# A change to a kernel

A Trainium2 kernel in Tile for eight cores. Each change is traced through the code before it is run; then its result is given, and at the end why.

## The inputs

From the reference program:

~~~python
D_MODEL = 2048
BATCH = 1
SEQ = 1024
DEPTH = 1
HEAD_DIM = 64
N_HEADS_DIL = 12
DIL_PATTERNS = ((128, 1), (512, 4), (2048, 16))
DIL_BLOCK = 128
N_HEADS_GLA = 4
GLA_DK = 128
GLA_DV = 256
GLA_GATE_RANK = 16
GLA_TAU = 16.0
GLA_CHUNK = 64
N_HEADS_MEM = 4
MEM_LEN = 256
REL_BUCKETS = 32
REL_MAX_DIST = 2048
EPS = 1e-6
NEG_INF = -1e30
D_DIL = N_HEADS_DIL * HEAD_DIM
D_GLA_K = N_HEADS_GLA * GLA_DK
D_GLA_V = N_HEADS_GLA * GLA_DV
D_MEM = N_HEADS_MEM * HEAD_DIM
D_MIX = D_DIL + D_GLA_V + D_MEM
IN_SIZES = (D_DIL, D_DIL, D_DIL,
            D_GLA_K, D_GLA_K, D_GLA_V,
            GLA_GATE_RANK,
            D_MEM,
            D_MIX)
D_IN_PROJ = sum(IN_SIZES)
IN_SPLIT_IDX = tuple(int(i) for i in np.cumsum(IN_SIZES)[:-1])
kernel_name = "hybrid_dilated_gla_memory_block"
_drawn_inputs = setup_float32
def setup_float32(seed: int = 0) -> dict:
    key = jax.random.key(0)
    ks = jax.random.split(key, 12)
    nrm = lambda k, shape, s: jax.random.normal(k, shape, jnp.float32) * s
    return {
        "x": nrm(ks[0], (BATCH, SEQ, D_MODEL), 1.0),
        "mem": nrm(ks[1], (BATCH, MEM_LEN, D_MODEL), 1.0),
        "norm_pre_w": 1.0 + nrm(ks[2], (DEPTH, D_MODEL), 0.02),
        "w_in": nrm(ks[3], (DEPTH, D_MODEL, D_IN_PROJ), D_MODEL ** -0.5),
        "rel_bias": nrm(ks[4], (REL_BUCKETS, N_HEADS_DIL), 0.1),
        "w_gla_gate2": nrm(ks[5], (DEPTH, GLA_GATE_RANK, D_GLA_K), GLA_GATE_RANK ** -0.5),
        "b_gla_gate": nrm(ks[6], (DEPTH, D_GLA_K), 0.1),
        "gla_norm_w": 1.0 + nrm(ks[7], (DEPTH, GLA_DV), 0.02),
        "mem_norm_w": 1.0 + nrm(ks[8], (DEPTH, D_MODEL), 0.02),
        "w_mem_kv": nrm(ks[9], (DEPTH, D_MODEL, 2 * D_MEM), D_MODEL ** -0.5),
        "w_out": nrm(ks[10], (DEPTH, D_MIX, D_MODEL), D_MIX ** -0.5),
        "norm_post_w": 1.0 + nrm(ks[11], (DEPTH, D_MODEL), 0.02),
    }
def setup_float32(seed=0):
    import zlib
    import numpy as np
    out = dict(_drawn_inputs(seed))
    spreads = {}
    factors = {'rel_bias': 6.885, 'gla_norm_w': 4.005, 'mem_norm_w': 8.0, 'norm_post_w': 4.111}
    for name, (base, spread) in spreads.items():
        noise = np.random.default_rng([zlib.crc32(name.encode()), seed]).standard_normal(out[name].shape)
        drawn = base * np.exp(spread * noise) if base else spread * noise
        out[name] = __import__('jax').numpy.asarray(drawn.astype(out[name].dtype))
    for name, factor in factors.items():
        out[name] = (out[name] * factor).astype(out[name].dtype)
    return out
def setup_inputs():
    return {k: jnp.asarray(v).astype(jnp.bfloat16) for k, v in setup_float32(0).items()}
~~~

## The kernel

This version passes the check below. Parts that the changes do not touch are left out, as marked.

~~~python
import itertools
import math
import ml_dtypes
import numpy as np
from concourse import bass, mybir
from concourse.libnrt import (
    TRN2_NUM_CORES_PER_NODE,
    PhysicalAddress,
    get_dma_mask_from_physical,
    logical_to_physical_core_id,
)
from concourse.kernels.custom_comms.operand import DstId, remote_transfer
# ... lines 13 to 16 left out
AX = mybir.AxisListType
POOL = mybir.EngineType.Pool
EPS = 1e-6
# ... lines 20 to 60 left out
def transfer(arm, rank, mask, sem, src, dst):
    lg = arm.logical - arm.logical % 8 + rank
    base = arm.pa.phys - arm.pa.phys % TRN2_NUM_CORES_PER_NODE
    phys = logical_to_physical_core_id(lg % TRN2_NUM_CORES_PER_NODE, arm.node_id_4 & 1, trn_type="TRN2")
    pa = PhysicalAddress.from_phys(base + phys)
    assert pa.rid == arm.pa.rid, (pa, arm.pa)
    legal = get_dma_mask_from_physical(arm.pa.phys % TRN2_NUM_CORES_PER_NODE, phys)
    assert mask & ~legal == 0, (hex(mask), hex(legal))
    return remote_transfer(
        dst_ids=[DstId(rid=pa.rid, pnc=pa.pnc)],
        dma_engine_mask=mask,
        remote_sem=sem.sem,
        src=src,
        dst=dst,
    )
# ... lines 76 to 79 left out
def spread(arm, ranks):
    masks, taken = {}, 0
# ... lines 82 to 86 left out
        masks[k] = sum(1 << e for e in mine)
        taken |= masks[k]
    return masks
class Plan:
    def __init__(self, banks):
        self.steps, self.banks, self.ahead = {}, banks, 0.0
    def add(self, name, eng, cost, fn, needs=(), bank=None, frees=None, idle=False):
        assert name not in self.steps
        for n in needs:
            assert n in self.steps, (name, n)
        self.steps[name] = dict(name=name, eng=eng, cost=cost, fn=fn, needs=list(needs), bank=bank, frees=frees, idle=idle, ahead=self.ahead)
    def run(self, busy):
# ... lines 99 to 106 left out
        while left:
# ... lines 108 to 122 left out
            _, n, t = best
# ... lines 124 to 137 left out
def kernel(tc, ins, outs):
    nc = tc.nc
    out = outs[0]
    V, S, T, G = nc.vector, nc.scalar, nc.tensor, nc.gpsimd
    x, mem, w_in, w_out, w_mem = (ins[k] for k in ("x", "mem", "w_in", "w_out", "w_mem_kv"))
    pid = nc.sync.partition_id()
# ... lines 144 to 165 left out
    ):
        def acc(name, shape=(128, 512), dt=F32):
            return accp.tile(list(shape), dt, name=name, tag="acc")
        turn = itertools.count()
        def tmp(shape, dt, name, bank=None):
            return tmpp.tile(shape, dt, name=name, tag=f"tmp{next(turn) % 5 if bank is None else bank}")
# ... lines 172 to 175 left out
        ident = sb.tile([128, 128], BF16, name="ident")
# ... lines 177 to 194 left out
        xr = [sb.tile([128, 2048], BF16, name=f"xr{t}", tag="row", bufs=4) for t in range(4)]
# ... lines 196 to 214 left out
        eps = sb.tile([128, 1], F32, name="eps")
# ... lines 216 to 243 left out
        G.memset(rbx[:], 1.0)
# ... lines 245 to 247 left out
        def bias_tiles():
            V.tensor_copy(out=rbx[0:32, :, :], in_=rb[:].unsqueeze(2).to_broadcast([32, 3, 32]))
            for pt_ in range(2):
                bp = tmp([96, 384], F32, f"bp{pt_}")
                T.matmul(bp[:], rbx[:].rearrange("q h r -> q (h r)"), tab[:, 384 * pt_ : 384 * pt_ + 384], start=True, stop=True)
                if pt_ == 1:
                    S.copy(out=bsrc[:, pt_, :], in_=bp[:])
# ... lines 255 to 260 left out
            for c in range(4):
                pr = slice(32 * c, 32 * c + 32)
# ... lines 263 to 269 left out
        d(out=rt[:], in_=rt_d[ds(pid, 1), :, :].rearrange("o q c -> (o q) c"))
        g2w = sb.tile([16, 128], BF16, name="g2w")
        gd(out=g2w[:], in_=ins["w_gla_gate2"][0])
        mr = sb.tile([128, 2048], BF16, name="mr", tag="row", bufs=4)
# ... lines 274 to 278 left out
        def stats_tiles(tag):
            ss = sb.tile([128, 4], F32, name=f"ss_{tag}")
            ja = sb.tile([128, 1024], BF16, name=f"ja_{tag}", tag="PT", bufs=2)
            jv = sb.tile([128, 1024], BF16, name=f"jv_{tag}", tag="PT", bufs=2)
            rstds[tag] = sb.tile([128, 2], F32, name=f"rstd_{tag}")
            return ss, ja, jv, rstds[tag]
        def square_v(jv, row, ss, c, lo, hi):
            V.tensor_tensor_reduce(
                out=jv[:, 0 : hi - lo], in0=row[:, lo:hi], in1=row[:, lo:hi], scale=1.0, scalar=0.0,
                op0=ALU.mult, op1=ALU.add, accum_out=ss[:, c : c + 1],
            )
        def square_s(ja, row, ss, c, lo, hi):
            S.activation(out=ja[:, 0 : hi - lo], in_=row[:, lo:hi], func=AF.Square, accum_out=ss[:, c : c + 1])
        def rsqrt(rstd, ss):
            S.activation(out=rstd[:, 1:2], in_=ss[:, 0:1], func=AF.Ln, scale=1.0 / 2048, bias=rstd[:, 0:1])
            S.activation(out=rstd[:, 1:2], in_=rstd[:, 1:2], func=AF.Exp, scale=-0.5)
        def rest_of(rstd, ss):
            V.tensor_scalar(out=rstd[:, 0:1], in0=ss[:, 1:2], scalar1=1.0 / 2048, scalar2=EPS, op0=ALU.mult, op1=ALU.add)
        def stats(row, tag):
            ss, ja, jv, rstd = stats_tiles(tag)
            square_s(ja, row, ss, 0, 0, 1024)
            square_v(jv, row, ss, 1, 1024, 2048)
            rest_of(rstd, ss)
            rsqrt(rstd, ss)
        def stats_first(row, tag):
            ss, ja, jv, rstd = stats_tiles(tag)
            for h0 in (0, 1024):
                square_s(ja[:, h0 // 2 : h0 // 2 + 512], row, ss, h0 // 512, h0, h0 + 512)
                square_v(jv[:, h0 // 2 : h0 // 2 + 512], row, ss, h0 // 512 + 1, h0 + 512, h0 + 1024)
            V.tensor_reduce(out=ss[:, 0:1], in_=ss[:], axis=AX.X, op=ALU.add)
            S.activation(out=rstd[:, 1:2], in_=ss[:, 0:1], func=AF.Ln, scale=1.0 / 2048, bias=eps[:])
            S.activation(out=rstd[:, 1:2], in_=rstd[:, 1:2], func=AF.Exp, scale=-0.5)
        def scale(row, tag):
            rstd = rstds[tag]
            for c0 in (0, 1024):
                V.tensor_scalar(
                    out=row[:, c0 : c0 + 1024], in0=row[:, c0 : c0 + 1024], scalar1=rstd[:, 1:2], scalar2=None, op0=ALU.mult
# ... lines 316 to 318 left out
        def xtile(t):
            ts_ = slice(128 * t, 128 * t + 128)
            for g in range(2):
                pt = xps[t] = tmp([128, 8, 128], BF16, f"xtp{t}{g}")
                for i in range(8):
                    k = 8 * g + i
                    T.transpose(pt[:, i, :], xr[t][:, 128 * k : 128 * k + 128], ident[:])
                if g == 0:
                    for q in (0, 4):
                        V.tensor_tensor(
                            out=xT[:, q : q + 4, ts_], in0=pt[:, q : q + 4, :],
                            in1=nwb[:, q : q + 4].unsqueeze(2).to_broadcast([128, 4, 128]), op=ALU.mult,
                        )
        def xrest(t):
            for i in range(8):
                S.activation(
                    out=xT[:, 8 + i, 128 * t : 128 * t + 128], in_=xps[t][:, i, :], func=AF.Copy, scale=npre[:, 8 + i : 9 + i]
# ... lines 336 to 341 left out
        HP = (slice(64, 128), slice(0, 64), slice(64, 128), slice(0, 64))
        NHP = (slice(0, 64), slice(64, 128), slice(0, 64), slice(64, 128))
        for h in range(4):
            G.memset(qz[h][NHP[h], :], 0.0)
            if h < 3:
                G.memset(qb[h][NHP[h], :], 0.0)
        krz = sb.tile([128, 2, 4, 128], BF16, name="krz")
        G.memset(krz[64:128, 0], 0.0)
        G.memset(krz[0:64, 1], 0.0)
# ... lines 351 to 356 left out
        def mm(o, l, r, k):
            T.matmul(o, l, r, start=(k == 0), stop=(k == 15))
        def full(W_, c0, name):
            ps = acc(name)
# ... lines 361 to 364 left out
        def job(W_, c0, name, done):
            ps = []
            def step(k):
                if k == 0:
                    ps.append(acc(name))
# ... lines 370 to 373 left out
        def later(n, fn):
            due.append([n, fn])
# ... lines 376 to 381 left out
        def fill(n):
            for _ in range(n):
# ... lines 384 to 391 left out
        on = [sb.tile([128, 512], BF16, name=f"on{i}") for i in range(2)]
        vbs = {}
        def vpart(t, k0, k1, c0=0, c1=448):
            if t not in vbs:
                vbs[t] = acc(f"v{t}")
            for k in range(k0, k1):
                T.matmul(
                    vbs[t][:, c0:c1], xT[:, k, 128 * t : 128 * t + 128], Wv[:, k, c0:c1],
                    start=(k == 0 and c0 == 0), stop=(k == 15 and c1 == 448), skip_group_check=True,
                )
        def vout(t):
            vb = vbs[t]
            V.tensor_copy(out=vrow[:, t, 64:192], in_=vb[:, 256:384])
            V.tensor_copy(out=vrow[:, t, 320:384], in_=vb[:, 384:448])
            last = S.copy(out=gv[:, t, :], in_=vb[:, 0:256])
            d(out=vph[32 * t : 32 * t + 32, :, 64:192], in_=vrow[:, t, 64:192])
            d(out=vph[32 * t : 32 * t + 32, :, 320:384], in_=vrow[:, t, 320:384])
            return last
        states = sb.tile([128, 8, 256], BF16, name="states")
        e1 = tc.collective(
            replica_groups=[list(range(8))],
            shared_outs=[rk12[:], rk0[:], rvph[:], rvl[:], rst[:], rmkv[:]],
            sems=4,
            alternate_barrier_sems=True,
        )
        cc = e1.__enter__()
        def pair_send(sem, items):
            for arm in tc.SwitchCoreId([POOL], n=128):
                mate = (arm.logical % 8) ^ 1
                cc.remote_dma_fused([transfer(arm, mate, m, cc.sems[sem], a, b) for m, a, b in items])
            cc.wait_inc(cc.sems[sem], 16, acquire=[b for _, _, b in items])
        ENG = {mybir.EngineType.PE, mybir.EngineType.DVE, mybir.EngineType.Activation, mybir.EngineType.Pool}
        order = tc.manual_schedule(engines=ENG)
        order.__enter__()
        warm = sb.tile([128, 512], BF16, name="warm", tag="th", bufs=2)
        V.memset(warm[:], 0.5)
        wp = tmp([128, 512], F32, "wp")
        def warm_up(n):
            for _ in range(n):
                T.matmul(wp[:], warm[:, 0:128], warm[:], start=True, stop=True)
        warm_up(11)
        stats_first(xr[0], "x0")
        scale(xr[0], "x0")
        pre_columns()
        ss1, ja1, jv1, rstd1 = stats_tiles("x1")
# ... lines 437 to 443 stand in the diff
        xrest(0)
        vpart(0, 0, 8, 0, 256)
        vpart(0, 0, 8, 256, 448)
        xtile(1)
        stats(xr[2], "x2")
        xrest(1)
        scale(xr[2], "x2")
        vpart(1, 0, 8)
        vpart(0, 8, 16, 0, 256)
        xtile(2)
        vpart(0, 8, 16, 256, 448)
        stats(xr[3], "x3")
        xrest(2)
        vout(0)
        scale(xr[3], "x3")
        vpart(1, 8, 16)
        vout(1)
        vpart(2, 0, 8)
        xtile(3)
        xrest(3)
        columns()
        vpart(2, 8, 16)
        vout(2)
        vpart(3, 0, 8)
        bias_tiles()
        vpart(3, 8, 16)
        v_copy = vout(3)
        stats(mr, "m0")
        scale(mr, "m0")
        wo = sb.tile([128, 16, 512], BF16, name="wo", tag="w16")
        memT = sb.tile([128, 16, 128], BF16, name="memT", tag="row", bufs=4)
        def gf(name):
            return sb.tile([128, 512], F32, name=name, tag="gf", bufs=4)
        def keys0(ps):
            S.copy(out=kglr[:], in_=ps[:])
        def keys12(ps):
            nonlocal key_copy
# ... lines 481 to 491 left out
        def held(after=None, **kw):
            ld = d(**kw)
            tc.add_manual_dep(
                ld.ins, (after or key_copy).ins.name,
                mybir.DependencyInfo(mybir.DependencyClass.Sync, mybir.DependencyReason.DATA),
                reason="keys first",
            )
        for k0 in (0, 8):
            ks = slice(k0, k0 + 8)
# ... lines 501 to 503 left out
        def mem_rows(g):
            pt = tmp([128, 8, 128], BF16, f"mtp{g}")
            for i in range(8):
                k = 8 * g + i
                T.transpose(pt[:, i, :], mr[:, 128 * k : 128 * k + 128], ident[:])
            V.tensor_tensor(
                out=memT[:, 8 * g : 8 * g + 8, :], in0=pt[:], in1=mwb[:, 8 * g : 8 * g + 8].unsqueeze(2).to_broadcast([128, 8, 128]), op=ALU.mult
# ... lines 511 to 513 left out
        zp = tmp([128, 512], F32, "zp")
        T.matmul(zp[:], g2w[:], kglr[0:16, :], start=True, stop=True)
        az, la = gf("az"), gf("la")
        S.activation(out=az[:], in_=zp[:], func=AF.Abs, bias=bg)
        V.tensor_scalar(out=la[:], in0=zp[:], scalar1=bg, scalar2=0.0, op0=ALU.add, op1=ALU.min)
        fill(3)
        S.activation(out=az[:], in_=az[:], func=AF.Exp, scale=-1.0)
        S.activation(out=az[:], in_=az[:], func=AF.Ln, bias=1.0)
        mem_rows(0)
        fill(3)
        V.tensor_tensor(out=la[:], in0=la[:], in1=az[:], op=ALU.subtract)
        cb, cf = gf("cb"), gf("cf")
        mem_rows(1)
        V.tensor_tensor_scan(out=cb[:], data0=reset[:], data1=la[:], initial=0.0, op0=ALU.mult, op1=ALU.add)
# ... lines 528 to 531 left out
        wpost = sb.tile([128, 512], BF16, name="wpost")
        held(out=wpost[:], in_=ins["norm_post_w"][0:1, ds(512 * p, 512)].to_broadcast([128, 512]))
        V.tensor_tensor_scan(out=cf[:], data0=onesm[:], data1=la[:], initial=0.0, op0=ALU.mult, op1=ALU.add)
        eb, enb, ef = (sb.tile([128, 512], BF16, name=n) for n in ("eb", "enb", "ef"))
        dec = sb.tile([128, 8], F32, name="dec")
        S.activation(out=enb[:], in_=cb[:], func=AF.Exp, scale=-1.0 / 16)
        S.activation(out=eb[:], in_=cb[:], func=AF.Exp, scale=1.0 / 16)
        S.activation(out=dec[:], in_=cb[:, 63:512:64], func=AF.Exp, scale=1.0 / 16)
        S.activation(out=ef[:], in_=cf[:], func=AF.Exp, scale=1.0 / 16)
        bias1m = sb.tile([128, 3, 256], F32, name="bias1m")
        G.tensor_copy(out=bias1m[:, :, 128:256], in_=bias1[:, :, 128:256])
        V.tensor_scalar(out=bias1m[:, :, 0:128], in0=bias1[:, :, 0:128], scalar1=rt[:, 1:2], scalar2=None, op0=ALU.add)
        V.tensor_scalar(out=bias23[:, :, 0:128], in0=bias23[:, :, 0:128], scalar1=rt[:, 1:2], scalar2=None, op0=ALU.add)
        while jobs or due:
            fill(1)
        for j in range(4):
            pj = (p, 3 - (p + 2) % 4, (p + 2) % 4, 3 - p)[j]
            cols = ds(512 * p, 512)
            held(out=wo[:, 4 * j, :], in_=w_out[0, ds(192 * pj + 64, 128), cols])
            held(out=wo[0:64, 4 * j + 1, :], in_=w_out[0, ds(1792 + 64 * pj, 64), cols])
            held(out=wo[64:128, 4 * j + 1, :], in_=w_out[0, ds(192 * pj, 64), cols])
            held(out=wo[:, 4 * j + 2 : 4 * j + 4, :], in_=w_out[0, ds(768 + 256 * pj, 256), cols].rearrange("(i q) c -> q i c", q=128))
        xres = sb.tile([128, 4, 512], BF16, name="xres", tag="row", bufs=4)
        held(out=xres[:], in_=x[0].rearrange("(t q) c -> q t c", q=128)[:, :, ds(512 * p, 512)])
        plan = Plan(range(5))
        add = plan.add
        t_ = {}
        def bank_tile(name, shape, dt, fn):
            def go_(bank):
                t_[name] = tmp(shape, dt, name, bank)
# ... lines 562 to 564 left out
        def project(name, W_, c0, evac, cols=None, shared=False):
            w = cols or slice(0, 512)
            n = w.stop - w.start
            for k in range(0, 16, 1 if n == 512 else 2):
                def step(k=k):
                    if k == 0 and not shared:
                        t_[name] = acc(name, (128, n))
# ... lines 572 to 574 left out
                if shared and k == 0:
                    add(f"{name}_{k}", "PE", 0.263, bank_tile(name, [128, n], F32, lambda _, step=step: step()), needs, bank=name, idle=True)
                else:
                    add(f"{name}_{k}", "PE", 0.263, step, needs, idle=True)
                fills.append(f"{name}_{k}")
            evac(fills[-1])
        def q_evac(h, bank, prev):
            add(f"qz{h}", "ACT", 0.48, lambda: S.activation(out=qz[h][HP[h], :], in_=t_[bank][HP[h], :], func=AF.Copy, scale=0.125), prev)
# ... lines 583 to 587 left out
        def ev_t2(last):
            q_evac(0, "t2", [last])
            q_evac(3, "t2", [last])
            evacs.append(["qz0", "qz3"])
        def ev_gq(last):
            add("qt", "DVE", 0.6, lambda: V.scalar_tensor_tensor(out=qt[:], in0=t_["gq"][:], scalar=dks, in1=eb[:], op0=ALU.mult, op1=ALU.mult), [last])
            add("qf", "DVE", 0.6, lambda: V.scalar_tensor_tensor(out=qf[:], in0=t_["gq"][:], scalar=dks, in1=ef[:], op0=ALU.mult, op1=ALU.mult), [last])
            evacs.append(["qt", "qf"])
        def ev_t0(last):
            q_evac(1, "t0", [last])
            q_evac(2, "t0", [last])
            evacs.append(["qz1", "qz2"])
        def ev_gk(last):
            add("kt", "DVE", 0.6, lambda: V.tensor_tensor(out=kt[:], in0=t_["gk"][:], in1=enb[:], op=ALU.mult), [last])
            evacs.append(["kt"])
        for q in range(4):
# ... lines 604 to 606 left out
            if q == 0:
                add("mkv0", "PE", 0.28, bank_tile("mkv", [128, 128], F32, lambda _, first=mkv_: first()), bank="mkv")
# ... lines 609 to 611 left out
        add("sendm", "POOL", 0.3, lambda: pair_send(3, [(0xFFFF, mkvs[:], rmkv[:])]), ["mkvs"])
        add("wirem", "LINK", 14.0, lambda: None, ["sendm"])
        def mvp_(t):
            T.transpose(t[:, 0, :], mkvs[64:128, :], ident[64:128, 64:128])
            T.transpose(t[:, 1, :], rmkv[64:128, :], ident[64:128, 64:128])
        add("mvp", "PE", 0.15, bank_tile("mvp", [128, 2, 64], BF16, mvp_), ["wirem"], bank="mvp")
        add("mvx", "DVE", 0.2, lambda: V.tensor_copy(out=mvx[:, :, 0:64], in_=t_["mvp"][:]), ["mvp"], frees="mvp")
        evacs += [[], [], []]
        project("gk", Wqk, 0, ev_gk)
        def kr_(t):
            for i in range(4):
                T.transpose(t[:, 128 * i : 128 * i + 128], kt[:, 128 * i : 128 * i + 128], ident[:])
        add("krp", "PE", 0.27, bank_tile("krp", [128, 512], BF16, kr_), ["kt"], bank="krp")
        add("kz0", "ACT", 0.45, lambda: S.copy(out=krz[0:64, 0].rearrange("q a b -> q (a b)"), in_=t_["krp"][0:64, :]), ["krp"])
        add("kz1", "ACT", 0.45, lambda: S.copy(out=krz[64:128, 1].rearrange("q a b -> q (a b)"), in_=t_["krp"][64:128, :]), ["krp", "kz0"], frees="krp")
        tns = {}
        for n in range(8):
            t, hf = divmod(n, 2)
            if hf == 0:
                def up_(u, t=t):
                    for i in range(2):
                        T.matmul(u[:, i, :], krz[:, i, t, :], gv[:, t, :], start=True, stop=True, skip_group_check=True)
                add(f"u{t}", "PE", 0.27, bank_tile(f"u{t}", [128, 2, 256], F32, up_), ["kz0", "kz1"], bank=f"u{t}")
            def tn_(n=n, t=t, hf=hf):
                tn = tns[n] = sb.tile([128, 256], F32, name=f"tn{n}", tag=f"tn{n % 3}")
                u = t_[f"u{t}"][:, hf, :]
                if n == 0:
                    V.tensor_copy(out=tn[:], in_=u)
                else:
                    V.scalar_tensor_tensor(out=tn[:], in0=tns[n - 1][:], scalar=dec[:, n - 1 : n], in1=u, op0=ALU.mult, op1=ALU.add)
            add(f"tn{n}", "DVE", 0.4, tn_, [f"u{t}"] + ([f"tn{n - 1}"] if n else []) + ([f"st{n - 3}"] if n > 2 else []), frees=f"u{t}" if hf else None)
            add(f"st{n}", "ACT", 0.4, lambda n=n: S.activation(out=states[:, n, :], in_=tns[n][:], func=AF.Copy, scale=dec[:, n : n + 1]), [f"tn{n}"])
        def send_states():
            pair_send(2, [(0xFFFF, states[:, 7, :], rst[:])])
            e1.__exit__(None, None, None)
        add("sends", "POOL", 0.3, send_states, ["st7", "sendm"])
        rr = sb.tile([128, 2, 3, 2, 512], BF16, name="rr", tag="st")
        rd, rg = rr[:, 0], rr[:, 1]
        ssr = sb.tile([128, 24], F32, name="ssr")
        e2 = sent = None
        def enter():
            nonlocal e2, cc, sent
# ... lines 654 to 660 stand in the diff
        def quad_send(sem, src, dst, acquire):
            for arm in tc.SwitchCoreId([POOL], n=512):
                me = arm.logical % 8
                peers = {j: 2 * ((me // 2) ^ j) + me % 2 for j in (1, 2, 3)}
                masks = spread(arm, peers.values())
                cc.remote_dma_fused([
                    transfer(arm, k, masks[k], cc.sems[sem], src, dst(j)) for j, k in peers.items()
                ], local_sem=sent)
                cc.wait_inc(sent, sum(bin(m).count("1") for m in masks.values()), acquire_for_writing=[src])
            cc.wait_inc(cc.sems[sem], 16, acquire=acquire)
        project("t2", Wq, 0, ev_t2)
        project("gq", Wqk, 128, ev_gq)
        project("t0", Wq, 128, ev_t0)
        def finish(name, bank, olo, mi, val, slot, before=()):
            ov, dv = slice(olo, olo + 64), slice(64 - olo, 128 - olo)
            def ln():
                t_["rd" + name] = sb.tile([128, 512], F32, name=f"rd_{name}", tag="rden" + slot)
                S.activation(out=t_["rd" + name][ov, :], in_=t_[bank][dv, :], func=AF.Ln)
            rd_ = lambda: t_["rd" + name][ov, :]
            add("rl" + name, "ACT", 0.48, ln, [val, *before])
            add("re" + name, "ACT", 0.52, lambda: S.activation(out=rd_(), in_=rd_(), func=AF.Exp, scale=-1.0), ["rl" + name])
            add("on" + name, "DVE", 0.6, lambda: V.tensor_tensor(out=on[mi][ov, :], in0=t_[bank][ov, :], in1=rd_(), op=ALU.mult), ["re" + name], frees=bank)
        def head(h):
            kh, rkh = (kglr, rk0) if h == 0 else (k12, rk12)
            L = M = Mn = J = P = PT = None
            reds = []
            for pi, pair in enumerate(((1, 2), (3, 0), (4, 5), (6, 7))):
                bank = f"lp{h}{pi}"
                def logits(lpp, pair=pair):
                    for i, u in enumerate(pair):
                        lp = lpp[:, i, :]
                        if u < 4:
                            lw = qb[h][:, 128 * u : 128 * u + 128]
                            if u == 0:
                                T.matmul(lp[:, 0:128], lw, rkh[:, 384:512], start=True, stop=True, skip_group_check=True)
                                T.matmul(lp[:, 128:256], lw, kh[:, 0:128], start=True, stop=True, skip_group_check=True)
                            else:
                                T.matmul(lp, lw, kh[:, 128 * u - 128 : 128 * u + 128], start=True, stop=True, skip_group_check=True)
                        else:
                            c = u - 4
                            lw = ph(qz[h], c)
                            T.matmul(lp[:, 0:128], lw, ph(rkh, c), start=True, stop=True, skip_group_check=True)
                            T.matmul(lp[:, 128:256], lw, ph(kh, c), start=True, stop=True, skip_group_check=True)
                add(bank, "PE", 0.22, bank_tile(bank, [128, 2, 256], F32, logits), [f"qb{h}" if pi < 2 else f"qz{h}"], bank=bank)
                for i, u in enumerate(pair):
                    def red(i=i, u=u, bank=bank):
                        nonlocal L, M
                        if L is None:
                            L = sb.tile([128, 8, 256], F32, name=f"L{h}", tag=f"A{h % 2}")
                            M = sb.tile([128, 8], F32, name=f"M{h}", tag="M", bufs=3)
                        bt = bias23[:, h, :] if u > 3 else (bias1m if u == 0 else bias1)[:, h, :]
                        V.tensor_tensor_reduce(
                            out=L[:, u, :], in0=t_[bank][:, i, :], in1=bt, scale=1.0, scalar=-3e38,
                            op0=ALU.add, op1=ALU.max, accum_out=M[:, u : u + 1],
                        )
                    before = [f"P{h - 2}{k}" for k in range(8)] if h > 1 else []
                    add(f"r{h}{u}", "DVE", 0.345, red, [bank] + before, frees=bank if i else None)
                    reds.append(f"r{h}{u}")
            def maxima():
                nonlocal Mn
                Mn = sb.tile([128, 8], BF16, name=f"Mn{h}", tag="Mn", bufs=3)
                V.tensor_scalar(out=Mn[:], in0=M[:], scalar1=-1.0, scalar2=None, op0=ALU.mult)
            def exchange(mp):
                for b in range(4):
                    T.matmul(mp[:, b, :], selt[:, b, :], Mn[:], start=True, stop=True, skip_group_check=True)
            def joint():
                nonlocal J
                J = sb.tile([128, 8], F32, name=f"J{h}", tag="J", bufs=3)
                mp = t_[f"mp{h}"]
                for c in range(4):
                    cs = slice(32 * c, 32 * c + 32)
# ... lines 732 to 736 left out
            for u in range(8):
                def expo(u=u):
                    nonlocal P
                    if P is None:
                        P = sb.tile([128, 8, 256], BF16, name=f"P{h}", tag=f"P{h % 2}")
                    S.activation(out=P[:, u, :], in_=L[:, u, :], func=AF.Exp, bias=J[:, u : u + 1])
                add(f"P{h}{u}", "ACT", 0.4, expo, [f"J{h}"] + ([f"w{h - 2}{g}" for g in range(2)] if h > 1 else []))
            for g in range(2):
                def turned(pp, g=g):
                    for i in range(4):
                        for s_ in range(2):
                            T.transpose(pp[:, i, s_, :], P[:, 4 * g + i, 128 * s_ : 128 * s_ + 128], ident[:])
                def keep(g=g):
                    nonlocal PT
# ... lines 751 to 753 left out
                add(f"w{h}{g}", "PE", 0.53, bank_tile(f"w{h}{g}", [128, 4, 2, 128], BF16, turned), [f"P{h}{4 * g + i}" for i in range(4)], bank=f"w{h}{g}")
                add(f"pt{h}{g}", "DVE", 0.6, keep, [f"w{h}{g}"] + ([f"val{h - 2}"] if h > 1 else []), frees=f"w{h}{g}")
            def values(ob):
                hv = slice(128 * h, 128 * h + 128)
                for u in (1, 2, 3, 0, 4, 5, 6, 7):
# ... lines 759 to 765 left out
                    for s_ in range(2):
                        T.matmul(
                            od, vs[s_], PT[:, u, s_, :],
                            start=(u == 1 and s_ == 0), stop=(u == 7 and s_ == 1),
                            skip_group_check=True,
# ... lines 771 to 776 left out
        Pm = sb.tile([128, 4, 256], BF16, name="Pm", tag="PT", bufs=2)
        PTm = sb.tile([128, 4, 2, 128], BF16, name="PTm", tag="PT", bufs=2)
        for g in range(2):
            def mlog(lp, g=g):
                for i in range(2):
                    t = 2 * g + i
                    for c, keys in enumerate((mkvs, rmkv)):
                        T.matmul(
                            lp[:, i, 128 * c : 128 * c + 128], qz[3][:, 128 * t : 128 * t + 128], keys[:],
                            start=True, stop=True, skip_group_check=True,
                        )
            def mmax(g=g):
                t_[f"nm{g}"] = sb.tile([128, 2], F32, name=f"nm{g}", tag="nm", bufs=4)
                V.tensor_reduce(out=t_[f"nm{g}"][:], in_=t_[f"lm{g}"][:], axis=AX.X, op=ALU.max, negate=True)
            add(f"lm{g}", "PE", 0.22, bank_tile(f"lm{g}", [128, 2, 256], F32, mlog), ["qz3", "wirem"], bank=f"lm{g}")
            add(f"nm{g}", "DVE", 0.6, mmax, [f"lm{g}"])
            for i in range(2):
                add(f"Pm{2 * g + i}", "ACT", 0.36, lambda g=g, i=i: S.activation(
                    out=Pm[:, 2 * g + i, :], in_=t_[f"lm{g}"][:, i, :], func=AF.Exp, bias=t_[f"nm{g}"][:, i : i + 1]
                ), [f"nm{g}"] + ([f"Pm{2 * g}"] if i else []), frees=f"lm{g}" if i else None)
        def mturn(pp):
            for t in range(4):
                for s_ in range(2):
                    T.transpose(pp[:, t, s_, :], Pm[:, t, 128 * s_ : 128 * s_ + 128], ident[:])
        def mval(ob):
            for s_ in range(2):
                T.matmul(ob[:].rearrange("q (a b) -> q a b", b=128), mvx[:, s_, :], PTm[:, :, s_, :], start=(s_ == 0), stop=(s_ == 1))
# ... lines 804 to 807 left out
        def scores(ap_):
            for t in range(4):
                sl = slice(128 * t, 128 * t + 128)
                T.matmul(ap_[:, sl], kt[:, sl], qt[:, sl], start=True, stop=True, skip_group_check=True)
        at = sb.tile([128, 512], BF16, name="at")
        add("ap", "PE", 0.27, bank_tile("ap", [128, 512], F32, scores), ["qt"], bank="ap")
        add("at", "DVE", 0.6, lambda: V.tensor_tensor(
            out=at[:].rearrange("q (t c) -> q t c", t=4), in0=t_["ap"][:].rearrange("q (t c) -> q t c", t=4), in1=cmask, op=ALU.mult,
        ), ["ap"], frees="ap")
        sq = {}
        def square_tile(i):
            sq[i] = sb.tile([128, 512], BF16, name=f"sq{i}", tag="th", bufs=2)
            return sq[i][:]
        gn = [sb.tile([128, 512], BF16, name=f"gn{i}", tag=("eb", "enb")[i]) for i in range(2)]
        for i in range(2):
            def outs_(g_, i=i):
                dv = slice(128 * i, 128 * i + 128)
                for t in range(4):
                    sl = slice(128 * t, 128 * t + 128)
                    T.matmul(g_[:, sl], gv[:, t, dv], at[:, sl], start=(t == 0), stop=False, skip_group_check=True)
                for n in range(1, 8):
                    sl = slice(64 * n, 64 * n + 64)
                    T.matmul(g_[:, sl], states[:, n - 1, dv], qt[:, sl], start=False, stop=False, skip_group_check=True)
                T.matmul(g_[:], rstm[:, dv], qf[:], start=False, stop=True, skip_group_check=True)
            add(f"go{i}", "PE", 0.77, bank_tile(f"go{i}", [128, 512], F32, outs_), ["at", "rstm", "qf", "st6"], bank=f"go{i}")
        def rounded():
            t_["gob"] = sb.tile([128, 512], BF16, name="gob", tag="PT", bufs=2)
            V.tensor_copy(out=t_["gob"][:], in_=t_["go0"][:])
        add("gob", "DVE", 0.6, rounded, ["go0", "ppm"])
        add("sq0", "DVE", 0.33, lambda: V.tensor_tensor(out=square_tile(0), in0=t_["gob"][:], in1=t_["gob"][:], op=ALU.mult), ["gob"])
        add("sq1", "ACT", 0.48, lambda: S.activation(out=square_tile(1), in_=t_["go1"][:], func=AF.Square), ["go1"])
        def sums(ssp):
            T.matmul(ssp[:], onesm[:, 0:128], sq[0][:], start=True, stop=True)
        add("sqs", "DVE", 0.33, lambda: V.tensor_tensor(out=sq[0][:], in0=sq[0][:], in1=sq[1][:], op=ALU.add), ["sq0", "sq1"])
        add("ssp", "PE", 0.27, bank_tile("ssp", [128, 512], F32, sums), ["sqs"], bank="ssp")
        grs = gf("grs")
        add("gr0", "ACT", 0.57, lambda: S.activation(out=grs[:], in_=t_["ssp"][:], func=AF.Ln, scale=1.0 / 256, bias=eps[:]), ["ssp"], frees="ssp")
        add("gr1", "ACT", 0.52, lambda: S.activation(out=grs[:], in_=grs[:], func=AF.Exp, scale=-0.5), ["gr0"])
        for i in range(2):
            add(f"gn{i}", "DVE", 0.67, lambda i=i: V.scalar_tensor_tensor(
                out=gn[i][:], in0=t_[f"go{i}"][:], scalar=gnw[:, i : i + 1], in1=grs[:], op0=ALU.mult, op1=ALU.mult
# ... lines 849 to 857 left out
        th_ = [gf("th23"), gf("th01")]
        N_ = 0.06 + 256 / 950
        A_ = 0.06 + 256 / 1100
        def gate(i, hf, other, ready, dst, land, sem):
            name = f"gp{i}{hf}"
            cols = slice(256 * hf, 256 * hf + 256)
            src = dst[:, cols]
            g = lambda: gate_tile(i, 0)[:, cols]
            b = lambda: gate_tile(i, 1)[:, cols]
            e = th_[i < 2][:, 256 * (i % 2) : 256 * (i % 2) + 256]
            def ev(last):
                if hf == 0:
                    add(f"g{name}", "DVE", N_, lambda: V.tensor_scalar(out=g(), in0=t_[name][:], scalar1=-60.0, scalar2=None, op0=ALU.max), [last])
                    add(f"e{name}", "ACT", A_, lambda: S.activation(out=e, in_=g(), func=AF.Exp, scale=-1.0), [f"g{name}"])
                    add(f"l{name}", "ACT", A_, lambda: S.activation(out=e, in_=e, func=AF.Ln, bias=1.0), [f"e{name}"])
                    add(f"b{name}", "ACT", A_, lambda: S.activation(out=b(), in_=e, func=AF.Exp, scale=-1.0), [f"l{name}"])
                    add(f"o{name}", "DVE", 0.2, lambda: V.tensor_tensor(out=g(), in0=g(), in1=other[:, cols], op=ALU.mult), [f"e{name}"] + ready)
                    add(f"m{name}", "DVE", 0.2, lambda: V.tensor_tensor(out=src, in0=b(), in1=g(), op=ALU.mult), [f"b{name}", f"o{name}"])
                    evacs.append([f"g{name}"])
                else:
                    add(f"b{name}", "ACT", A_, lambda: S.activation(out=b(), in_=t_[name][:], func=AF.Tanh, scale=0.5), [last, "tanh"])
                    add(f"g{name}", "DVE", N_, lambda: V.scalar_tensor_tensor(out=g(), in0=t_[name][:], scalar=0.5, in1=other[:, cols], op0=ALU.mult, op1=ALU.mult), [last, f"b{name}"] + ready, frees=name if i > 1 else None)
                    add(f"m{name}", "DVE", N_, lambda: V.scalar_tensor_tensor(out=src, in0=b(), scalar=1.0, in1=g(), op0=ALU.add, op1=ALU.mult), [f"b{name}", f"g{name}"])
                    if i < 2:
                        evacs.append([f"g{name}", f"b{name}"])
                add(f"send{name}", "POOL", 0.3, lambda: quad_send(sem, src, lambda j: land[:, j - 1, cols], [land[:, :, cols]]), [f"m{name}", "enter"])
                add(f"wire{name}", "WIRE", 4.0 if hf == 0 else 2.0, lambda: None, [f"send{name}"])
            return ev
        for hf in range(2):
            rows = slice(256 * hf, 256 * hf + 256)
            if hf == 1:
                add("tanh", "ACT", 1.3, lambda: S.preload_act_table_set("exp_and_others"), [f"bgp{i}0" for i in range(4)] + ["rem", "reh0", "reh1", "reh2"])
            for i, c0 in ((2, 320), (3, 448), (1, 0), (0, 128)):
                other, ready, dst, land = {
                    2: (gn[0], ["gn0"], mg[:, 0, :], rg[:, :, 0, :]),
                    3: (gn[1], ["gn1"], mg[:, 1, :], rg[:, :, 1, :]),
                    1: (on[1], ["onm", "onh0"], md[:, 1, :], rd[:, :, 1, :]),
                    0: (on[0], ["onh1", "onh2"], md[:, 0, :], rd[:, :, 0, :]),
                }[i]
                project(f"gp{i}{hf}", Wg, c0, gate(i, hf, other, ready, dst, land, 4 * hf + i), rows, shared=hf == 1 and i > 1)
        plan.run({"DVE": 1.5, "ACT": 2.0})
        S.preload_act_table_set("natural_log_exp_and_others")
        ys = [acc(f"y{t}") for t in range(3)]
        yss = sb.tile([128, 5], F32, name="yss")
        yb = sb.tile([128, 4], F32, name="yb")
        yr = sb.tile([128, 4], F32, name="yr")
        yw = {}
# ... lines 905 to 942 stand in the diff
            V.tensor_tensor(out=yw[t][:], in0=ys[t][:], in1=wpost[:], op=ALU.mult)
        def part(t, idx, first=False, last=False):
# ... lines 945 to 966 stand in the diff
            part(t, MB)
            part(t, DA, last=True)
# ... lines 969 to 1004 stand in the diff
~~~

## The check

Each version is built for the chip and then run in the instruction-level simulator with its race detector on. The run must end, and the outputs must be finite and agree with the reference within bounds. A version can fail by a data race, a semaphore race, a deadlock, NaN or inf, wrong values, a read of memory that it has not written, or a refusal by the build. The simulator fills memory that was never written with NaN and refuses most reads of bytes that still belong to an earlier tile. Tile gives a tile its slot at its first write; tiles of one tag take their slots in the order in which the code first writes them, while other ready work may be reordered; a deadlock over slots is found when the kernel is built. The race detector takes semaphore waits and drains, with what follows from them, as order. Queue order serves between TensorE's matmuls and transposes, except in the row-tile case below; on another engine it does not order a compute instruction's write after an earlier compute instruction's read, whatever the distance. It also counts as data races, when nothing orders them, two engines on one PSUM bank and 32-partition quadrant, reads included; two matmuls from different row tiles of one tiling mode into one bank and quadrant; and two Pool instructions in which different Q7 cores both read or both write the same 16 partitions, the cores being counted from each operand's start partition. A wait on an engine's compute instruction covers its earlier compute instructions. Most reads of SBUF or PSUM bytes last written under another tensor's name are refused, padding included.

## Change 1, to the kernel above

~~~diff
--- before.py
+++ after.py
@@ -437,7 +437,7 @@
         square_s(ja1, xr[1], ss1, 0, 0, 1024)
         square_s(jv1, xr[1], ss1, 1, 1024, 2048)
         xtile(0)
-        warm_up(4)
+        warm_up(2)
         rest_of(rstd1, ss1)
         rsqrt(rstd1, ss1)
         scale(xr[1], "x1")
@@ -654,7 +654,11 @@
             e2 = tc.collective(replica_groups=[list(range(8))], shared_outs=[rr[:], ssr[:, 0:3]], sems=10, alternate_barrier_sems=True)
             cc = e2.__enter__()
             sent = cc.sems[8]
+        fin3 = [sb.tile([128, 4, 516], BF16, name=f"fin3{r}", tag="row", bufs=4) for r in range(2)]
+        x31 = sb.tile([128, 4, 512], BF16, name="x31", tag="row", bufs=4)
         add("enter", "POOL", 0.3, enter, ["sends"])
+        for i, z in enumerate((*fin3, x31)):
+            add(f"zero{i}", "POOL", 2.0, lambda z=z: G.memset(z[:], 0.0), ["enter"])
         add("rst", "WIRE", 2.3, lambda: None, ["sends"])
         rstm = sb.tile([128, 256], BF16, name="rstm")
         add("rstm", "DVE", 0.2, lambda: V.tensor_scalar(out=rstm[:], in0=rst[:], scalar1=rt[:, 0:1], scalar2=None, op0=ALU.mult), ["rst"])
@@ -905,38 +909,38 @@
         def yk(y, t, j, i, first=False, last=False, cols=slice(0, 512)):
             src = (md if i < 2 else mg)[:, i % 2, :] if j == 0 else (rd if i < 2 else rg)[:, j - 1, i % 2, :]
             T.matmul(y[:], src[:, 128 * t : 128 * t + 128], wo[:, 4 * j + i, cols], start=first, stop=last)
-        def put(t, cols, last):
-            n = cols.stop - cols.start
+        snd3 = sb.tile([128, 516], BF16, name="snd3")
+        sums3 = snd3[:, 512:516].bitcast(F32)
+        def put(sem, src, dst, acquire, count, senders=range(8), last=False, wait=True):
             for arm in tc.SwitchCoreId([POOL], n=512):
                 me = arm.logical % 8
                 pp_, r = divmod(me, 2)
                 if me == 0:
-                    if last:
-                        cc.wait_inc(cc.sems[4 + t], 56 * (512 // n), acquire=[fin[0][t][:, 512:2048], fin[1][t]])
+                    if wait:
+                        cc.wait_inc(cc.sems[sem], count, acquire=acquire)
+                    continue
+                if me not in senders:
                     continue
                 lm = legal_mask(arm, 0)
                 taken = [e for e in range(16) if lm >> e & 1][(8 * (pp_ % 2) if bin(lm).count("1") == 16 else 0):][:8]
                 mask = sum(1 << e for e in taken)
-                at0 = 512 * pp_ + cols.start
-                cc.remote_dma_fused([
-                    transfer(arm, 0, mask, cc.sems[4 + t], xres[:, t, cols], fin[r][t][:, at0 : at0 + n])
-                ], local_sem=sent)
-                cc.wait_inc(sent, 8, acquire_for_writing=[xres[:, t, cols]], block_collective=(t == 3 and last))
+                cc.remote_dma_fused([transfer(arm, 0, mask, cc.sems[sem], src, dst(pp_, r))], local_sem=sent)
+                cc.wait_inc(sent, 8, acquire_for_writing=[src], block_collective=last)
         def norm_send(t):
             tr = sb.tile([128, 1], F32, name=f"tr{t}", tag="nm", bufs=4)
-            V.tensor_reduce(out=tr[:], in_=ssr[:, 6 * t : 6 * t + (6 if t == 3 else 3)], axis=AX.X, op=ALU.add)
+            V.tensor_reduce(out=tr[:], in_=ssr[:, 6 * t : 6 * t + 3], axis=AX.X, op=ALU.add)
             S.activation(out=yr[:, t : t + 1], in_=tr[:], func=AF.Ln, scale=1.0 / 2048, bias=yb[:, t : t + 1])
             S.activation(out=yr[:, t : t + 1], in_=yr[:, t : t + 1], func=AF.Exp, scale=-0.5)
-            for cols in (slice(0, 256), slice(256, 512)) if t == 3 else (slice(0, 512),):
-                V.scalar_tensor_tensor(
-                    out=xres[:, t, cols], in0=yw[t][:, cols], scalar=yr[:, t : t + 1], in1=xres[:, t, cols], op0=ALU.mult, op1=ALU.add
-                )
-                put(t, cols, cols.stop == 512)
-        def square_rows(t, src, c, w):
+            V.scalar_tensor_tensor(
+                out=xres[:, t, :], in0=yw[t][:], scalar=yr[:, t : t + 1], in1=xres[:, t, :], op0=ALU.mult, op1=ALU.add
+            )
+            put(4 + t, xres[:, t, :], lambda q, r: fin[r][t][:, 512 * q : 512 * q + 512], [fin[0][t][:, 512:2048], fin[1][t]], 56)
+        def square_rows(c, src, w, to):
             jk = sb.tile([128, 512], BF16, name=f"jk{c}", tag="th", bufs=2)
-            return S.activation(out=jk[:, 0:w], in_=src, func=AF.Square, accum_out=yss[:, c : c + 1])
+            return S.activation(out=jk[:, 0:w], in_=src, func=AF.Square, accum_out=to)
+        row_sums = {}
         def finish_rows(t):
-            square_rows(t, ys[t][:], t, 512)
+            row_sums[t] = square_rows(t, ys[t][:], 512, yss[:, t : t + 1])
             quad_send(t or 9, yss[:, t : t + 1], lambda j: ssr[:, 6 * t + j - 1 : 6 * t + j], [ssr[:, 6 * t : 6 * t + 3]])
             V.tensor_scalar(out=yb[:, t : t + 1], in0=yss[:, t : t + 1], scalar1=1.0 / 2048, scalar2=EPS, op0=ALU.mult, op1=ALU.add)
             yw[t] = gf(f"yw{t}")
@@ -945,22 +949,52 @@
             n = [(j, i) for j in range(4) for i in idx]
             for q, (j, i) in enumerate(n):
                 yk(ys[t], t, j, i, first=first and q == 0, last=last and q == len(n) - 1)
-        last_sum = None
         def last_rows():
-            nonlocal last_sum
-            yw[3] = gf("yw3")
             for hf in range(2):
                 cols = slice(256 * hf, 256 * hf + 256)
                 y = acc(f"y3{hf}", (128, 256))
                 n = [(j, i) for i in GL + MB + DA for j in range(4)]
                 for q, (j, i) in enumerate(n):
                     yk(y, 3, j, i, first=q == 0, last=q == 15, cols=cols)
-                last_sum = square_rows(3, y[:], 3 + hf, 256)
-                if hf == 1:
-                    quad_send(3, yss[:, 3:5], lambda j: ssr[:, 16 + 2 * j : 18 + 2 * j], [ssr[:, 18:24]])
-                    V.tensor_reduce(out=yb[:, 3:4], in_=yss[:, 3:5], axis=AX.X, op=ALU.add)
-                    V.tensor_scalar(out=yb[:, 3:4], in0=yb[:, 3:4], scalar1=1.0 / 2048, scalar2=EPS, op0=ALU.mult, op1=ALU.add)
-                V.tensor_tensor(out=yw[3][:, cols], in0=y[:], in1=wpost[:, cols], op=ALU.mult)
+                square_rows(3 + hf, y[:], 256, sums3[:, hf : hf + 1])
+                V.tensor_tensor(out=snd3[:, cols], in0=y[:], in1=wpost[:, cols], op=ALU.mult)
+                piece = slice(256 * hf, 256 * hf + 256 + 4 * hf)
+                put(7, snd3[:, piece], lambda q, r: fin3[r][:, q, piece], [fin3[0][:, 1:4], fin3[1][:]], 112, last=hf == 1, wait=hf == 1)
+        def finish_last():
+            blocks = []
+            for n in range(8):
+                r, q = divmod(n, 4)
+                blk = tmp([128, 512], F32, f"blk{n}", n) if n < 5 else acc(f"blk{n}")
+                xb = x30[:, 512 * q : 512 * q + 512] if r == 0 else x31[:, q, :]
+                T.matmul(blk[:], ident[:], xb, start=True, stop=False, skip_group_check=True)
+                blocks.append(blk)
+            q3 = sb.tile([128, 4], F32, name="q3")
+            V.tensor_reduce(out=q3[:, 2:3], in_=sums3, axis=AX.X, op=ALU.add)
+            V.tensor_scalar(out=q3[:, 2:3], in0=q3[:, 2:3], scalar1=1.0 / 2048, scalar2=EPS, op0=ALU.mult, op1=ALU.add)
+            for r in range(2):
+                V.tensor_reduce(out=q3[:, r : r + 1], in_=fin3[r][:, 1 - r : 4, 512:516].bitcast(F32), axis=AX.XY, op=ALU.add)
+            for r in range(2):
+                S.activation(out=q3[:, r : r + 1], in_=q3[:, r : r + 1], func=AF.Ln, scale=1.0 / 2048, bias=eps[:] if r else q3[:, 2:3])
+            S.activation(out=q3[:, 0:2], in_=q3[:, 0:2], func=AF.Exp, scale=-0.5)
+            dg = []
+            for r in range(2):
+                dg.append(sb.tile([128, 128], BF16, name=f"dg{r}"))
+                V.tensor_scalar(out=dg[r][:], in0=ident[:], scalar1=q3[:, r : r + 1], scalar2=None, op0=ALU.mult)
+            for n in range(8):
+                r, q = divmod(n, 4)
+                yb_ = snd3[:, 0:512] if n == 0 else fin3[r][:, q, 0:512]
+                T.matmul(blocks[n][:], dg[r][:], yb_, start=False, stop=True, skip_group_check=True)
+            for n in range(8):
+                r, q = divmod(n, 4)
+                o = o3[r][:, 512 * q : 512 * q + 512]
+                if n % 2:
+                    V.tensor_copy(out=o, in_=blocks[n][:])
+                else:
+                    S.copy(out=o, in_=blocks[n][:])
+        def part(t, idx, first=False, last=False):
+            n = [(j, i) for j in range(4) for i in idx]
+            for q, (j, i) in enumerate(n):
+                yk(ys[t], t, j, i, first=first and q == 0, last=last and q == len(n) - 1)
         GL, MB, DA = (2, 3), (1,), (0,)
         for t in range(3):
             part(t, GL, first=True)
@@ -969,36 +1003,43 @@
             finish_rows(t)
             if t == 0:
                 e2.__exit__(None, None, None)
-                fin3 = [sb.tile([128, 2048], BF16, name=f"fin3{r}", tag="row", bufs=4) for r in range(2)]
                 f0, f1 = (sb.tile([128, 2, 2048], BF16, name=f"fin{t}", tag=f"A{t}") for t in range(2))
                 f2 = sb.tile([128, 2, 2048], BF16, name="fin2", tag="Wqk")
-                fin = [[f0[:, r], f1[:, r], f2[:, r], fin3[r][:]] for r in range(2)]
+                fin = [[f0[:, r], f1[:, r], f2[:, r]] for r in range(2)]
                 e3 = tc.collective(
                     replica_groups=[list(range(8))],
-                    shared_outs=[ssr[:, 3:24], f0[:], f1[:], f2[:], fin3[0][:], fin3[1][:]],
+                    shared_outs=[ssr[:, 3:24], f0[:], f1[:], f2[:], fin3[0][:], fin3[1][:], x31[:]],
                     sems=9,
                     alternate_barrier_sems=True,
                 )
                 cc = e3.__enter__()
                 sent = cc.sems[8]
+                put(3, xres[:, 3, :], lambda q, r: x31[:, q, :], [x31[:]], 32, senders=(1, 3, 5, 7))
+                x30 = sb.tile([128, 2048], BF16, name="x30", tag="PTh0")
+                d(out=x30[:], in_=x[0, 384:512, :])
+                o3 = [sb.tile([128, 2048], BF16, name=f"o3{r}", tag=f"P{r}") for r in range(2)]
             norm_send(t)
         last_rows()
-        norm_send(3)
+        finish_last()
         order.__exit__(None, None, None)
         e3.__exit__(None, None, None)
         stores = tc.manual_schedule(engines={mybir.EngineType.SP})
         stores.__enter__()
-        for t in range(4):
+        for t in range(3):
             with tc.If(pid == 0):
                 d(out=out[0, 128 * t : 128 * t + 128, 0:512], in_=xres[:, t, :])
                 for r in range(2):
                     for c in range(2):
                         r0, c0 = 512 * r + 128 * t + 64 * c, 512 * (1 - r)
                         ld = d(out=out[0, r0 : r0 + 64, c0:2048], in_=fin[r][t][64 * c : 64 * c + 64, c0:2048])
-                        if t == 1:
+                        if t == 0 and r == 1:
                             tc.add_manual_dep(
-                                ld.ins, last_sum.ins.name,
+                                ld.ins, row_sums[2].ins.name,
                                 mybir.DependencyInfo(mybir.DependencyClass.Sync, mybir.DependencyReason.DATA),
-                                reason="the last sums first",
+                                reason="the sums first",
                             )
+        with tc.If(pid == 0):
+            for r in range(2):
+                for c in range(2):
+                    d(out=out[0, 512 * r + 384 : 512 * r + 512, 1024 * c : 1024 * c + 1024], in_=o3[r][:, 1024 * c : 1024 * c + 1024])
         stores.__exit__(None, None, None)
~~~

### Trace

1. Diff in order.
- `warm_up(4)` becomes `warm_up(2)`, on PSUM tile `wp`.
- `fin3` (two tiles, [128,4,516]) and `x31` move into tag "row"; three Pool `memset` steps follow "enter".
- `put` becomes general in semaphore, source, destination, count and senders; `snd3` [128,516] holds a product and two fp32 sums.
- `norm_send` loses its t == 3 branch, and `square_rows` takes its accumulator target.
- `last_rows` sends unnormalised halves on semaphore 7.
- `finish_last` builds eight PSUM blocks and fills `o3`.
- e3 gains `x31`, a put on semaphore 3, `x30` in "PTh0" and `o3` in "P0"/"P1".
- Stores run for t in 0..2, then `o3`; the manual dependency moves.

2. Warm-up. Both counts write `wp` with start and stop true, and the printed lines never read it. Only timing changes.

3. Tag "row", four slots. First writes run xr0..xr3, mr, Wm, memT, xres, fin3[0], fin3[1], x31. Can the last three find slots while xres is live? xr0..xr3 and mr are dead after the transposes. memT is read by the mkv projection, and the zero steps need "enter", which needs "sends", "sendm" and "mkvs". By then memT's readers are issued. Live at the end are xres, two fin3 and x31: exactly four. The slot grows from 4096 to 4128 bytes, 128 bytes in all; `snd3`, `dg` and `q3` add under 2 KiB. The space total cannot be formed from the printed lines, and the growth is small.

4. The memsets. Each covers the whole tile from partition 0, so each Q7 core keeps its own 16 partitions. SBUF is legal for Pool. Could a peer's remote write land before the memset? Peers write only inside e3, whose `shared_outs` names `fin3` and `x31`. Entering e3 therefore follows these writes, and its ready exchange precedes peers' sends. Cores other than 0 read zeros later, not NaN.

5. Semaphores in e3, nine of them, indices 0..8. `quad_send` uses 1 and 2 there (`t or 9` gives 9 only for t = 0, in e2 with ten). Row puts use 4, 5, 6; `x31` uses 3; the last tile uses 7; `sent` is 8. No index is doubled.
Counts: semaphore 4 gets 7 senders × 8 engines = 56. Semaphore 3 gets 4 × 8 = 32. Semaphore 7 gets 7 × 8 × 2 = 112, with one wait at hf = 1 for the full total, so a partial sum of two DMAs in flight cannot satisfy it.

6. Deadlock on Pool? Core 0 waits for 32 on semaphore 3 right after e3 opens; odd cores send `xres[:, 3]` there, needing only the loaded xres. Core 0 then waits for 56 on semaphore 4, for which the other cores need only sums already exchanged in e2. The later rounds repeat this. Senders wait only on local `sent` for 8. At hf = 0 core 0's arm simply continues. No cycle appears.

7. The sent pieces. hf = 0 sends columns 0:256; hf = 1 sends 256:516, which includes both sums. `sums3` starts at byte 1024 and is 4-byte aligned, a bitcast of the same tile, so the name remains `snd3`. In `fin3` a q row is 1032 bytes, also a multiple of 4. The second half writes columns 256:516 while the first DMA reads 0:256: disjoint. Nothing rewrites `snd3`.

8. Row sums. Core 2q+r lands in `fin3[r][:, q]`. For r = 0 on core 0 the reduce takes q = 1..3, six values, and the bias carries core 0's own two sums/2048 + EPS. For r = 1 it takes q = 0..3, eight values, with `eps` as bias. Each total covers 2048 columns. The wait acquires `fin3[0][:, 1:4]` and all of `fin3[1]`, exactly the parts read; block 0 reads `snd3`. On other cores Ln receives at least 1e-6, so it stays finite.

9. PSUM blocks. Blocks 0..4 use tags tmp0..tmp4; blocks 5..7 use "acc". Suppose three acc buffers, as three live `ys` suggest: y30 and y31 follow ys[0] and ys[1], block 5 follows ys[2], block 6 follows y30 and block 7 follows y31. Their readers, the square and the multiply, are issued earlier and need no block. Does one block's start=True spoil another? The Trainium skill's PSUM page confines that clearing to the output's 2 KiB bank, and each [128,512] fp32 block fills one bank. The ident matmul sets the bits, and the `dg` matmul adds to it.

10. Values. A block is x + rstd·(y·wpost). `x30` loads rows 384:512 of the core's local input; the xres view shows each core holds 512 rows, so core 0's are the r = 0 half. `x31[:, q]` comes from cores 2q+1 with their column slices. Rounding `dg` and `snd3` to bf16 adds roughly 0.2 to 0.4 percent to one term, next to a bf16 output. The exact bound is not printed, a residual doubt.

11. New SBUF users. `x30` takes 4096 bytes in "PTh0"; the line naming that tag's other users is left out. Its load comes after the plan, so earlier readers are issued. `o3` is 4096 bytes, as is a P tile; the P tiles are read only by plan steps. The eight copies fill both o3 tiles in disjoint 512-column parts, DVE on odd blocks and ACT on even ones, from separate banks. Scalar operands are fp32 columns; matmul operands are bf16 in SBUF.

12. Stores. Tiles t = 0..2 read xres and fin, acquired by semaphores 4, 5, 6; o3 is read through its own dependencies. `row_sums[2]` is the returned activation, issued before the store, and depends on no store, so the moved edge closes no cycle. The output rows 384:512 and 896:1024 are written once. The repeated `part` is identical.

13. Weighing. The riskiest new access is the read of `fin3` on every core; the whole-tile memsets and the 112 wait with its acquire list cover it. Rounding and unseen tag lines are the remaining doubts. The forecast is that the version will pass.

Verdict before the run: it passes the check (chance of passing: 77 in 100).

### Result

The version produced NaN or inf.

~~~text
concourse.bass_interp.WorkerFailure: Worker process crashed during simulation: 4 (exit code 1), 8 (exit code 1)
Worker 4 raised bass_rust.NonfiniteError: snd3_10075 has 3 nan elements, 0.009014423076923078%
(The other workers' errors are in this exception's `raised`, and on stderr.)
~~~

## Trying a fix

The message reports 3 NaN among elements of snd3. 3 divided by 0.009014423076923078% is 33280 = 128 x 260, the size of the bf16 slice 256:516 that the second `put(7, ...)` sends. Its last four columns are no bf16 numbers: `sums3` bitcasts them to two fp32 sums. The low half of a finite fp32 is arbitrary, and a bf16 whose eight exponent bits are all ones is not finite, about 1 in 256 patterns; each core sends 256 such halves. The change's `snd3` tile of 516 bf16 columns set this off. The transfer needs an fp32 element type, under which the sums are themselves and a pair of finite bf16 products is a finite fp32. `fin3` has the same layout and is given the same type. Typing both tiles keeps the single message and its counts.

~~~diff
--- before.py
+++ after.py
@@ -655,5 +655,5 @@
             cc = e2.__enter__()
             sent = cc.sems[8]
-        fin3 = [sb.tile([128, 4, 516], BF16, name=f"fin3{r}", tag="row", bufs=4) for r in range(2)]
+        fin3 = [sb.tile([128, 4, 258], F32, name=f"fin3{r}", tag="row", bufs=4) for r in range(2)]
         x31 = sb.tile([128, 4, 512], BF16, name="x31", tag="row", bufs=4)
         add("enter", "POOL", 0.3, enter, ["sends"])
@@ -910,6 +910,6 @@
             src = (md if i < 2 else mg)[:, i % 2, :] if j == 0 else (rd if i < 2 else rg)[:, j - 1, i % 2, :]
             T.matmul(y[:], src[:, 128 * t : 128 * t + 128], wo[:, 4 * j + i, cols], start=first, stop=last)
-        snd3 = sb.tile([128, 516], BF16, name="snd3")
-        sums3 = snd3[:, 512:516].bitcast(F32)
+        snd3 = sb.tile([128, 258], F32, name="snd3")
+        sums3 = snd3[:, 256:258]
         def put(sem, src, dst, acquire, count, senders=range(8), last=False, wait=True):
             for arm in tc.SwitchCoreId([POOL], n=512):
@@ -958,6 +958,6 @@
                     yk(y, 3, j, i, first=q == 0, last=q == 15, cols=cols)
                 square_rows(3 + hf, y[:], 256, sums3[:, hf : hf + 1])
-                V.tensor_tensor(out=snd3[:, cols], in0=y[:], in1=wpost[:, cols], op=ALU.mult)
-                piece = slice(256 * hf, 256 * hf + 256 + 4 * hf)
+                V.tensor_tensor(out=snd3[:, 128 * hf : 128 * hf + 128].bitcast(BF16), in0=y[:], in1=wpost[:, cols], op=ALU.mult)
+                piece = slice(128 * hf, 128 * hf + 128 + 2 * hf)
                 put(7, snd3[:, piece], lambda q, r: fin3[r][:, q, piece], [fin3[0][:, 1:4], fin3[1][:]], 112, last=hf == 1, wait=hf == 1)
         def finish_last():
@@ -973,5 +973,5 @@
             V.tensor_scalar(out=q3[:, 2:3], in0=q3[:, 2:3], scalar1=1.0 / 2048, scalar2=EPS, op0=ALU.mult, op1=ALU.add)
             for r in range(2):
-                V.tensor_reduce(out=q3[:, r : r + 1], in_=fin3[r][:, 1 - r : 4, 512:516].bitcast(F32), axis=AX.XY, op=ALU.add)
+                V.tensor_reduce(out=q3[:, r : r + 1], in_=fin3[r][:, 1 - r : 4, 256:258], axis=AX.XY, op=ALU.add)
             for r in range(2):
                 S.activation(out=q3[:, r : r + 1], in_=q3[:, r : r + 1], func=AF.Ln, scale=1.0 / 2048, bias=eps[:] if r else q3[:, 2:3])
@@ -983,5 +983,5 @@
             for n in range(8):
                 r, q = divmod(n, 4)
-                yb_ = snd3[:, 0:512] if n == 0 else fin3[r][:, q, 0:512]
+                yb_ = (snd3[:, 0:256] if n == 0 else fin3[r][:, q, 0:256]).bitcast(BF16)
                 T.matmul(blocks[n][:], dg[r][:], yb_, start=False, stop=True, skip_group_check=True)
             for n in range(8):
~~~

Both ends of the transfer are now fp32, the sums are read as the numbers they are, and every bf16 reader views only product bytes. Byte offsets, the 4128-byte slot, the two messages and the counts 8 and 112 are unchanged. The new risk is the bitcast from fp32 to bf16 on the product's output and on the matmul's moving operand. A later fault in `finish_last` may have been hidden, since the run stopped before it; both weigh moderately. Chance of passing: 80 in 100.

The patched version passed the check.

The pass confirms that the bf16 view of the sums raised the message. The patch only quiets the check: the same bytes travel in the same two messages, and the patched version was not run on a chip. It gives up some scrutiny, since an fp32 element takes its exponent from its upper product alone. "each core sends 256 such halves" is false: core 0 sends none. "The transfer needs an fp32 element type" is too wide: it does not hold for the products.

## Why change 1 failed

The deciding rule, that a DMA source is tested for non-finite values at the dtype of its access, comes from the message and the pass. Before the change the sums were fp32 in `yss` and `ssr`, and the bf16 puts of `xres` carried no sums. The Trainium skill's DMA page describes the default operation as a memcpy. On a chip the sums would arrive intact (not run), so only the checker objects.

The trace in hindsight. Step 7 went wrong. It said "`sums3` starts at byte 1024 and is 4-byte aligned, a bitcast of the same tile, so the name remains `snd3`", and closed on alignment, name and overlap. It assumed that bytes valid as fp32 are harmless in a bf16 read. The printed lines showed otherwise: `put` sends `snd3[:, piece]` without a bitcast, while the check names NaN or inf as a failure. Listing the dtype of each access to columns 512:516 would have met the fp32 writes and the bf16 read.

Step 8's finiteness argument covered only the fp32 input of Ln.

Step 6 is also false as worded: `cc.wait_inc` by default holds no engine, so core 0 does not stop on semaphore 3 or 4, and senders do not stop on `sent`. Later users of the acquired buffers wait (for `sent`, later writers of the source); with the last put's `block_collective=last` Pool waits too. Its conclusion of no cycle is unaffected.

Two smaller slips change nothing: step 1 has `fin3` move into tag "row", where the old `fin3` already was, and step 7 has the second half write columns 256:516, although columns 512:514 are written at `hf == 0`.

To carry over. When a change packs fp32 values into a bf16 tile by bitcast, check the dtype of every later read of those bytes, a DMA source included: the low halves can read as NaN under a finiteness check.
